# A change to a kernel

A Trainium2 kernel in raw Bass. Each change is traced through the code before it is run; then its result is given, and at the end why.

## The inputs

From the reference program:

~~~python
D_MODEL = 1024
BATCH = 1
SEQ = 512
DEPTH = 1
D_MIX = D_MODEL
GDN_HEADS = 4
GDN_DK = 128
GDN_DV = 128
GDN_QK = GDN_HEADS * GDN_DK
GDN_V = GDN_HEADS * GDN_DV
GDN_CONV = 4
GDN_CHUNK = 64
CF_CH = D_MIX - GDN_V
CF_KERNEL = 31
N_EXPERTS = 32
TOP_K = 4
D_FF = D_MODEL
SWIGLU_LIMIT = 7.0
SWIGLU_ALPHA = 1.702
MOE_BLOCK = 128
NORM_EPS = 1e-6
OFF_Q = 0
OFF_K = OFF_Q + GDN_QK
OFF_V = OFF_K + GDN_QK
OFF_Z = OFF_V + GDN_V
OFF_B = OFF_Z + GDN_V
OFF_A = OFF_B + GDN_HEADS
OFF_CF = OFF_A + GDN_HEADS
IN_COLS = OFF_CF + 2 * CF_CH
kernel_name = "hybrid_gdn_conformer_moe_block"
_drawn_inputs = setup_inputs
def setup_inputs(seed: int = 0) -> dict:
    key = jax.random.key(seed)
    ks = jax.random.split(key, 20)
    f32 = jnp.float32
    nrm = lambda k, shape, sc: jax.random.normal(k, shape, f32) * sc
    return {
        "x": jax.random.normal(ks[0], (BATCH, SEQ, D_MODEL), f32),
        "attn_norm_w": 1.0 + nrm(ks[1], (DEPTH, D_MODEL), 0.02),
        "w_in": nrm(ks[2], (DEPTH, D_MODEL, IN_COLS), D_MODEL ** -0.5),
        "gdn_conv_w": nrm(ks[3], (DEPTH, GDN_CONV, 2 * GDN_QK + GDN_V), GDN_CONV ** -0.5),
        "gdn_a_log": jnp.log(jax.random.uniform(ks[4], (DEPTH, GDN_HEADS), f32, 1.0, 16.0)),
        "gdn_dt_bias": nrm(ks[5], (DEPTH, GDN_HEADS), 0.1),
        "gdn_norm_w": 1.0 + nrm(ks[6], (DEPTH, GDN_DV), 0.02),
        "cf_dw_w": nrm(ks[7], (DEPTH, CF_KERNEL, CF_CH), CF_KERNEL ** -0.5),
        "cf_dw_b": nrm(ks[8], (DEPTH, CF_CH), 0.02),
        "cf_ln_w": 1.0 + nrm(ks[9], (DEPTH, CF_CH), 0.02),
        "cf_ln_b": nrm(ks[10], (DEPTH, CF_CH), 0.02),
        "w_out": nrm(ks[11], (DEPTH, D_MIX, D_MODEL), D_MIX ** -0.5),
        "ffn_norm_w": 1.0 + nrm(ks[12], (DEPTH, D_MODEL), 0.02),
        "w_router": nrm(ks[13], (DEPTH, D_MODEL, N_EXPERTS), D_MODEL ** -0.5),
        "b_router": nrm(ks[14], (DEPTH, N_EXPERTS), 0.01),
        "w_gate_up": nrm(ks[15], (DEPTH, N_EXPERTS, D_MODEL, 2 * D_FF), D_MODEL ** -0.5),
        "b_gate_up": nrm(ks[16], (DEPTH, N_EXPERTS, 2 * D_FF), 0.02),
        "w_down": nrm(ks[17], (DEPTH, N_EXPERTS, D_FF, D_MODEL), D_FF ** -0.5),
        "b_down": nrm(ks[18], (DEPTH, N_EXPERTS, D_MODEL), 0.02),
        "final_norm_w": 1.0 + nrm(ks[19], (D_MODEL,), 0.02),
    }
def setup_inputs(seed=0):
    import zlib
    import numpy as np
    out = dict(_drawn_inputs(seed))
    spreads = {}
    factors = {'gdn_dt_bias': 4.383, 'b_gate_up': 5.714, 'b_down': 6.606, 'final_norm_w': 2.831}
    for name, (base, spread) in spreads.items():
        noise = np.random.default_rng([zlib.crc32(name.encode()), seed]).standard_normal(out[name].shape)
        drawn = base * np.exp(spread * noise) if base else spread * noise
        out[name] = __import__('jax').numpy.asarray(drawn.astype(out[name].dtype))
    for name, factor in factors.items():
        out[name] = (out[name] * factor).astype(out[name].dtype)
    return out
~~~

## The kernel

This version passes the check below. Parts that the changes do not touch are left out, as marked.

~~~python
from contextlib import ExitStack
import concourse.bass as bass
from concourse import mybir
F32 = mybir.dt.float32
I32 = mybir.dt.int32
BF16 = mybir.dt.bfloat16
ALU = mybir.AluOpType
ACT = mybir.ActivationFunctionType
AX_X = mybir.AxisListType.X
P = 128
CHUNK = 64
TOP_K = 4
# ... lines 13 to 15 left out
GROUP = 32
GROUPS = 4
CAP = GROUP * GROUPS
STAGES = 4
def block_kernel(nc, x, attn_norm_w, w_in, gdn_conv_w, gdn_a_log, gdn_dt_bias, gdn_norm_w, cf_dw_w, cf_dw_b,
                 cf_ln_w, cf_ln_b, w_out, ffn_norm_w, w_router, b_router, w_gate_up, b_gate_up, w_down,
                 b_down, final_norm_w, out):
    _, SEQ, D = x.shape
# ... lines 24 to 29 left out
    E = w_router.shape[2]
    T = SEQ // P
    KC = D // P
    CT = CF // P
    TH = T * H
    HALF = D // 2
    QD = D // 4
# ... lines 37 to 40 left out
    SLOT = 2 * D
    NR_ROWS = SEQ
    PAST = 4 * SEQ
    ROUNDS_MAX = -(-SEQ // CAP)
# ... lines 45 to 49 left out
    with ExitStack() as ctx:
# ... lines 51 to 54 left out
        ring = sb("ring", 8 * SLOT)
        dslots = sb("dslots", 4 * SLOT)
        rows = sb("rows", T * D)
        hbuf = sb("hbuf", T * D)
        wq = sb("wq", 8 * 512)
# ... lines 60 to 66 left out
        ffnw = sb("ffnw", D)
# ... lines 68 to 70 left out
        idx = sb("idx", STAGES * GROUPS, I32)
        idx_in, idx_out = sb("idx_in", GROUPS, I32), sb("idx_out", GROUPS, I32)
# ... lines 73 to 77 left out
        def view(t, start, *dims):
            n = 1
            for d in dims:
                n *= d
            v = t[:, start:start + n]
            names = "abcd"[:len(dims)]
            if len(dims) > 1:
                v = v.rearrange(f"p ({' '.join(names)}) -> p {' '.join(names)}",
                                **{names[i]: dims[i] for i in range(1, len(dims))})
            return v
        xr = view(rows, 0, T, D)
# ... lines 89 to 91 left out
        x2 = view(hbuf, 0, T, D)
        wqT = view(wq, 0, H, 2 * T, P)
        bgu_rows = wq[0:E, 0:2 * D]
# ... lines 95 to 100 left out
        assert o0 <= 4 * SLOT
        xn = view(convbuf, 0, 2, D)
        thbuf = convbuf[:, 2 * (SEQ + CONV - 1):]
        o0 = 2 * D
# ... lines 105 to 109 left out
        xnT = [view(qkbuf, D * i, KC, P) for i in range(2)]
# ... lines 111 to 119 left out
        lmask = {s: consts[:, (8 + i) * P:(9 + i) * P] for i, s in enumerate(LEVELS)}
# ... lines 121 to 140 left out
        dtb, nA, bro = take(H), take(H), take(E)
        thb, beta, betah, ya, ym, ye, yl, gg = (take(T, H) for _ in range(8))
        gc, eg, ge, kts = (take(T, H) for _ in range(4))
        gtB = take(2, TH)
        rso, rsl = take(H), take(H)
        ss2, rstd2 = take(T), take(T)
        lg = take(E)
        m8, e4, pr4, sums = take(8), take(TOP_K), take(TOP_K), take(2)
        lgd, hits = take(E), take(E)
        pos = take(T, E)
        slot_gate = take(STAGES, GROUPS)
        rnd = take(8)
        rowf = take(GROUPS)
        fold = take(2 * H)
        leftf, cnt = take(E), take(E)
        assert off[0] <= 1600, off[0]
        Gm = view(kbg, 0, T, E)
        Gr = view(kbg, 2 * T * E + 8, T, E)
        Msk = kbg[:, T * E:T * E + T * E // 2].bitcast(BF16).rearrange("p (t e) -> p t e", t=T)
        i8 = kbg[:, 2 * T * E:2 * T * E + 8]
        S = view(sqbuf, 0, H, P)
        vn = view(sqbuf, SEQ, H, P)
        osb = [view(dslots, CT * (SEQ + PAD) + CT * SEQ + i * SEQ, H, P) for i in range(2)]
        osq = view(dslots, CT * (SEQ + PAD) + CT * SEQ + 2 * SEQ, H, P)
        mixT = [view(dslots, CT * (SEQ + PAD) + CT * SEQ + (3 + i) * SEQ, H, P) for i in range(2)]
        normrow = view(dslots, CT * (SEQ + PAD) + CT * SEQ + 5 * SEQ, P)
        router = take(KC, E)
        assert off[0] <= 2048, off[0]
        lgT = vbuf[:, 0:P]
        GT = vbuf[0:E, :]
        bdn = intra[0:E, 0:D]
        ab_sb = thbuf[:, 0:SEQ]
        prow = qkbuf[0:52, 0:CF]
        xg = view(wq, 0, GROUPS, QD)
        xT = view(wq, CAP * 8, GROUPS, KC * GROUP)
        hidT = view(wq, CAP * 16, GROUPS, 2, KC * GROUP)
        sg = view(zrows, 0, GROUPS, KC * GROUP)
        u2 = view(zrows, CAP * 8, GROUPS, KC * GROUP)
# ... lines 179 to 184 stand in the diff
        xn_dram = nc.dram_tensor("xn_rows", [NR_ROWS, D], F32, kind="Internal").ap()
        acc_dram = nc.dram_tensor("acc_rows", [NR_ROWS, D], F32, kind="Internal").ap()
        xn_q = xn_dram.rearrange("r (j n) -> (r j) n", j=4)
        acc_q = acc_dram.rearrange("r (j n) -> (r j) n", j=4)
        x_in = [sem(f"x_in{t}") for t in range(T)]
        xres_in = [sem(f"xres_in{t}") for t in range(T)]
        slot_in = [sem(f"slot_in{i}") for i in range(12)]
        param_in, gate_in, bias_in, late_in, wr_in = (sem(n) for n in
                                                      ("param_in", "gate_in", "bias_in", "late_in", "wr_in"))
        fin_in = [sem(f"fin_in{t}") for t in range(T)]
        acc_out, last_out = sem("acc_out"), sem("last_out")
        xn_out = [sem(f"xn_out{i}") for i in range(2)]
        act_self, dve_self, pool_self = sem("act_self"), sem("dve_self"), sem("pool_self")
        consts_ready, masks_ready = sem("consts_ready"), sem("masks_ready")
        params_turned, params_ready, bias_turned, bias_ready = (sem(n) for n in (
            "params_turned", "params_ready", "bias_turned", "bias_ready"))
        rstdx_ready, xs_ready, x_turned, h_act, h_dve = (sem(n) for n in (
            "rstdx_ready", "xs_ready", "x_turned", "h_act", "h_dve"))
        ab_done, ab_copied, ab_turned, g_ready, gsum_done, gc_ready = (sem(n) for n in (
            "ab_done", "ab_copied", "ab_turned", "g_ready", "gsum_done", "gc_ready"))
        cnt_read = sem("cnt_read")
        ab_dve, ab_act, ga_ready, fold_ready = sem("ab_dve"), sem("ab_act"), sem("ga_ready"), sem("fold_ready")
        proj_done, proj_act, proj_dve = (sem(n) for n in ("proj_done", "proj_act", "proj_dve"))
        conv_ready, tanh_ready, silu_ready, sq_ready = (sem(n) for n in (
            "conv_ready", "tanh_ready", "silu_ready", "sq_ready"))
        ssum_done, rs_ready, norm_ready = sem("ssum_done"), sem("rs_ready"), sem("norm_ready")
        gcb_done, kk_done, qk_done, kv_turned = (sem(n) for n in ("gcb_done", "kk_done", "qk_done", "kv_turned"))
        diff_ready, dec_ready, dmask_ready, egb_ready = (sem(n) for n in (
            "diff_ready", "dec_ready", "dmask_ready", "egb_ready"))
        a_ready, in_ready, kv_ready, qd_ready = (sem(n) for n in ("a_ready", "in_ready", "kv_ready", "qd_ready"))
        p_done, p_ready, xx_done, xx_ready = (sem(n) for n in ("p_done", "p_ready", "xx_done", "xx_ready"))
        uw_done, uw_ready = sem("uw_done"), sem("uw_ready")
        cacc_ready, mean_done, xc_ready, csq_ready, var_done, crs_ready, cy_ready, cth_ready, cmix_ready = (
            sem(n) for n in ("cacc_ready", "mean_done", "xc_ready", "csq_ready", "var_done", "crs_ready",
                             "cy_ready", "cth_ready", "cmix_ready"))
        ws_done, vn_ready, su_done, s_ready, o_done, o_copied = (sem(n) for n in (
            "ws_done", "vn_ready", "su_done", "s_ready", "o_done", "o_copied"))
        osq_ready, oss_ready, ors_ready, mix_ready, mix_turned, mixT_ready = (sem(n) for n in (
# ... lines 223 to 230 left out
        hot_ready, idx_done, idx_ready, gathered, xt_ready = (sem(n) for n in (
            "hot_ready", "idx_done", "idx_ready", "gathered", "xt_ready"))
        gu_used, hid_ready, g2_ready, sg_ready, act_ready = (sem(n) for n in (
            "gu_used", "hid_ready", "g2_ready", "sg_ready", "act_ready"))
        d_used, y_ready, scattered, y_last = sem("d_used"), sem("y_ready"), sem("scattered"), sem("y_last")
        d_last = [sem(f"d_last{g}") for g in range(GROUPS)]
        fss_ready, fin_ready, pool_step, landed = (sem(n) for n in ("fss_ready", "fin_ready", "pool_step",
                                                                    "landed"))
# ... lines 239 to 266 left out
        LAST_ORDER = (0, 2, 3, 1)
# ... lines 268 to 275 left out
        def unit_ap(u):
            return view(ring, (u % 8) * SLOT, KC, 256) if u < NU - 2 else view(ring, (u % 8) * SLOT, 4, 512)
        def tokens_left(engine, i):
            return engine.value_load(left[0:1, bass.ds(i, 1)], min_val=0, max_val=SEQ)
# ... lines 280 to 287 left out
        def _(sp):
            sp.dma_start(xr[:, 0, :], x2d[0:P, :]).then_inc(x_in[0], 16)
            for i, v in enumerate((cf_dw_b, cf_ln_w, cf_ln_b)):
# ... lines 291 to 296 left out
            for u in range(NU):
# ... lines 298 to 304 left out
                sp.dma_start(unit_ap(u), src).then_inc(slot_in[u % 8], 16)
            for i in range(4):
                sp.wait_ge(proj_done, LAST_TILE[4 + i] + 1)
                sp.dma_start(view(ring, (4 + i) * SLOT, 2, D), wout[:, 2 * i:2 * i + 2, :]).then_inc(
                    slot_in[4 + i], 16)
            def gate_up(i, c):
                e = i % E
                src = w_gate_up[0, e].rearrange("(p c) n -> p c n", c=KC)[:, c, :]
                sp.dma_start(view(ring, c * SLOT, SLOT), src).then_inc(slot_in[c], 16)
            def down_rows(e, u):
                return w_down[0, e].rearrange("(p c) n -> p c n", c=KC)[:, 2 * u:2 * u + 2, :]
            def down(i, u):
                e = i % E
                sp.dma_start(view(dslots, u * SLOT, 2, D), down_rows(e, u)).then_inc(slot_in[8 + u], 16)
# ... lines 319 to 327 left out
            for u in range(4):
                if u == 2:
                    sp.wait_ge(gathered, 16 * GROUPS)
# ... lines 331 to 336 left out
            with sp.Fori(2, m + 2) as i:
# ... lines 338 to 343 left out
            for u in range(4):
                sp.wait_ge(gu_used, m * KC + (KC + 2 * u + 2))
                sp.dma_start(view(ring, u * SLOT, 2, D), down_rows(E - 1, u)).then_inc(slot_in[u], 16)
            sp.wait_ge(scattered, m * (16 * GROUPS) + 32 * GROUPS)
# ... lines 348 to 355 left out
        def _(pool):
# ... lines 357 to 393 left out
            own.mark(nc.gpsimd.iota(thr, pattern=[[CAP, ROUNDS_MAX - 1]], base=CAP, channel_multiplier=0,
# ... lines 395 to 397 left out
            own.mark(nc.gpsimd.iota(view(slot_no, 0, GROUPS, 4, GROUP),
                                    pattern=[[GROUP, GROUPS], [0, 4], [1, GROUP]], base=1, channel_multiplier=0,
                                    allow_small_or_imprecise_dtypes=True))
            for j in range(4):
                a = GROUP * j
                own.settle()
                own.mark(nc.gpsimd.memset(past[a:a + GROUP, :], float(PAST + j)))
# ... lines 405 to 427 left out
            pool.wait_ge(xc_ready, CT)
            for j in range(CT):
                nc.gpsimd.tensor_tensor(ubuf[:, j, 0:SEQ], cacc[:, j, :], cacc[:, j, :], ALU.mult).then_inc(
                    csq_ready, 1)
            for t in range(T):
                pool.wait_ge(o_copied, 2 * t + 2)
                if t >= 1:
                    pool.wait_ge(oss_ready, t)
                nc.gpsimd.tensor_tensor(osq, osb[t % 2], osb[t % 2], ALU.mult).then_inc(osq_ready, 1)
            tgv = view(tg, 0, T, E, 5)
            def split(t):
                g, r = Gm[:, t, :], Gr[:, t, :]
                part = lambda k: tgv[:, t, :, k:k + 1].rearrange("p e o -> p (e o)")
                pool.wait_ge(gm_ready, t + 1)
                own.mark(nc.gpsimd.tensor_copy(part(2), g))
                own.settle()
                own.mark(nc.gpsimd.tensor_tensor(r, g, part(2), ALU.subtract))
                own.settle()
                own.mark(nc.gpsimd.tensor_copy(part(3), r))
                own.settle()
                own.mark(nc.gpsimd.tensor_tensor(r, r, part(3), ALU.subtract))
                own.settle()
                nc.gpsimd.tensor_copy(part(4), r).then_inc(tg_ready, 1)
            for t in range(T):
                if t == T - 1:
                    split(t - 1)
                pool.wait_ge(xn_ready, t + 1)
                pool.dma_start(xn_dram[t * P:(t + 1) * P, :], xn[:, t % 2, :]).then_inc(xn_out[t % 2], 16)
                if 1 <= t < T - 1:
                    split(t - 1)
            split(T - 1)
            for i in range(2):
                pool.wait_ge(xn_out[i], 16 * T // 2)
            def fetch_rows(now, stage, copies):
                nc.gpsimd.tensor_copy(now[:, :], idx[:, bass.ds(stage * GROUPS, GROUPS)]).then_inc(rows_known, 1)
                pool.wait_ge(rows_known, copies)
                pool.sem_inc(pool_step, 1)
            def gather(g):
# ... lines 466 to 475 stand in the diff
            def full_or_idle(i, full, empty):
                tokens = tokens_left(pool, i)
                with pool.If(tokens > 2 * GROUP):
                    full(2)
                    with pool.If(tokens > 3 * GROUP):
                        full(3)
                    with pool.Else():
                        empty(3)
                with pool.Else():
                    empty(2)
                    empty(3)
            pool.wait_ge(idx_ready, 1)
            fetch_rows(idx_in, 0, 1)
            for g in range(GROUPS):
                gather(g)
            for t in range(T):
                pool.wait_ge(acc_ready, t + 1)
                pool.dma_start(acc_dram[t * P:(t + 1) * P, :], x2[:, t, :]).then_inc(acc_out, 16)
            pool.wait_ge(idx_ready, 2)
            pool.wait_ge(xt_ready, 1)
            fetch_rows(idx_in, 1, 2)
            for g in range(GROUPS):
                gather(g)
            pool.wait_ge(acc_out, 16 * T)
            pool.wait_ge(route_ready, 1)
            m = visits_less_two(pool)
            pool.sem_inc(landed, 1)
            pool.wait_ge(idx_ready, 3)
            pool.wait_ge(xt_ready, 2)
# ... lines 505 to 511 stand in the diff
                fetch_rows(idx_in, (i + 2) % STAGES, i * 2 + 2)
                for g in range(2):
                    gather(g)
                full_or_idle(i + 2, gather, lambda g: idle(g - 2, gathered))
                pool.wait_ge(y_ready, i + 1)
                pool.sem_inc(pool_step, 1)
                fetch_rows(idx_out, (i - 1) % STAGES, i * 2 + 3)
                for g in range(2):
                    scatter(g)
# ... lines 521 to 532 stand in the diff
            own = Own(act, act_self)
            A = nc.scalar.activation
            act.preload_act_table_set("natural_log_exp_and_others")
            act.dma_start(prow[0:TAPS, :], cf_dw_w[0]).then_inc(param_in, 16)
            act.dma_start(wab, win[:, :, OFF_BA:OFF_BA + 2 * H]).then_inc(gate_in, 16)
            act.dma_start(dtb, gdn_dt_bias[0:1, :].to_broadcast([P, H])).then_inc(gate_in, 16)
            act.dma_start(nA, gdn_a_log[0:1, :].to_broadcast([P, H])).then_inc(gate_in, 16)
            act.wait_ge(consts_ready, 1)
            for t in range(T):
                act.wait_ge(x_in[t], 16)
                own.mark(A(zrows[:, (t % 2) * D:(t % 2) * D + D], xr[:, t, :], ACT.Square,
                           accum_out=ssx[:, t:t + 1]))
                own.settle()
                own.mark(A(rstdx[:, t:t + 1], ssx[:, t:t + 1], ACT.Ln, bias=epst, scale=1.0 / D))
                own.settle()
                A(rstdx[:, t:t + 1], rstdx[:, t:t + 1], ACT.Exp, scale=-0.5).then_inc(rstdx_ready, 1)
            act.dma_start(bgu_rows, b_gate_up[0]).then_inc(bias_in, 16)
            act.dma_start(router, w_router[0].rearrange("(c p) e -> p c e", p=P)).then_inc(wr_in, 16)
            act.dma_start(bro, b_router[0:1, :].to_broadcast([P, E])).then_inc(wr_in, 16)
            act.dma_start(ffnw[:, :], ffn_norm_w[0:1, :].to_broadcast([P, D])).then_inc(wr_in, 16)
            act.wait_ge(params_ready, 1)
            for c in range(0, KC, 2):
                act.wait_ge(x_turned, c + 1)
                A(hT[:, c, :], bank[c][:, :], ACT.Copy, scale=PT[:, c % CT, 46 + c // CT:47 + c // CT]
                  ).then_inc(h_act, 1)
            act.wait_ge(ab_done, 1)
            A(ab_sb, bank[3][:, :], ACT.Copy).then_inc(ab_copied, 1)
            act.wait_ge(ab_turned, 1)
            act.wait_ge(gate_in, 48)
            act.wait_ge(ab_dve, 1)
            A(thb, view(bank[4], 0, T, 2 * H)[:, :, 0:H], ACT.Tanh, scale=0.5).then_inc(ab_act, 1)
            act.preload_act_table_set("natural_log_exp_and_others")
            own.mark(A(nA, nA, ACT.Exp))
            own.mark(A(ye, ya, ACT.Exp, scale=-1.0))
            own.settle()
            A(yl, ye, ACT.Ln, bias=one1).then_inc(ab_act, 1)
            act.wait_ge(gsum_done, 1)
            act.wait_ge(gc_ready, 1)
# ... lines 571 to 573 left out
            def tile_copy(s):
# ... lines 575 to 583 left out
                elif kind == "qkv":
# ... lines 585 to 588 left out
                    A(preb[i % 2][:, CONV - 1:], bank_of(s)[:, :], ACT.Copy).then_inc(proj_act, 1)
# ... lines 590 to 617 left out
            def gdn(h, k):
# ... lines 619 to 627 left out
                if k == GDN_STEPS - 1:
                    act.wait_ge(uw_done, h + 1)
                    A(uval[:, h, :, :], view(bank[3], 0, T, P), ACT.Copy).then_inc(uw_ready, 1)
                    w = view(bank[4], 0, T, 2, CHUNK)
                    d = wqT[:, h, :, :].rearrange("p (t f) c -> p t f c", f=2)
                    A(d[:, :, 0, 0:CHUNK], w[:, :, 0, :], ACT.Copy).then_inc(uw_ready, 1)
                    A(d[:, :, 1, CHUNK:P], w[:, :, 1, :], ACT.Copy).then_inc(uw_ready, 1)
            for s in range(NT + 1):
# ... lines 636 to 645 left out
                if s == 5:
                    act.wait_ge(bias_turned, 1)
                    A(bgu.rearrange("p a b -> p (a b)"), bank[5][:, :], ACT.Copy).then_inc(bias_ready, 1)
# ... lines 649 to 658 left out
            def o_copy(n):
# ... lines 660 to 664 left out
                A(osb[t % 2][b:b + CHUNK, :, :], view(bank[3 + n % 2], 0, H, P)[ob:ob + CHUNK, :, :],
                  ACT.Copy).then_inc(o_copied, 1)
# ... lines 667 to 673 left out
            def mixT_copy(t):
# ... lines 675 to 677 left out
                A(mixT[t % 2], view(bank[6], 0, H, P), ACT.Copy).then_inc(mixT_ready, 1)
            def x2_square(t):
                act.wait_ge(x2_ready, t + 1)
                own.mark(A(zrows[:, 0:D], x2[:, t, :], ACT.Square, accum_out=ss2[:, t:t + 1]))
                own.settle()
            def x2_rstd(t):
                own.mark(A(rstd2[:, t:t + 1], ss2[:, t:t + 1], ACT.Ln, bias=epst, scale=1.0 / D))
                own.settle()
                A(rstd2[:, t:t + 1], rstd2[:, t:t + 1], ACT.Exp, scale=-0.5).then_inc(rstd2_ready, 1)
            def xnT_copy(t):
# ... lines 688 to 690 left out
                ins = A(xnT[t % 2][:, 0:4, :], view(bank[3], 0, 4, P), ACT.Copy)
                if t < T - 1:
                    ins = A(xnT[t % 2][:, 4:8, :], view(bank[4], 0, 4, P), ACT.Copy)
                ins.then_inc(xnT_ready, 1)
            def lgT_copy(t):
# ... lines 696 to 698 left out
                A(lgT, bank[5][:, 0:P], ACT.Copy).then_inc(lgT_copied, 1)
# ... lines 700 to 725 left out
            x2_rstd(0)
            xnT_copy(0)
            x2_square(1)
            x2_rstd(1)
            mixT_copy(3)
            lgT_copy(0)
            x2_square(2)
            x2_rstd(2)
            xnT_copy(1)
            top_exp(0)
            lgT_copy(1)
            xnT_copy(2)
            top_exp(1)
            lgT_copy(2)
            top_exp(2)
            x2_square(3)
            xnT_copy(3)
            x2_rstd(3)
            lgT_copy(3)
            top_exp(3)
            act.wait_ge(gt_done, 1)
            A(GT, bank[7][0:E, :], ACT.Copy).then_inc(gt_copied, 1)
            act.wait_ge(route_ready, 1)
            m = visits_less_two(act)
            def results(stage):
                gates = slot_gate.rearrange("p s g -> p (s g)")
                for g in range(GROUPS):
                    ins = A(yb[:, g, :], bank[4 + g // 2][:, (g % 2) * QD:(g % 2 + 1) * QD], ACT.Copy,
                            scale=gates[:, bass.ds(stage * GROUPS + g, 1)])
                ins.then_inc(y_ready, 1)
            def sigmoid_gate(visit):
                act.wait_ge(g2_ready, visit)
                A(sg, g2, ACT.Sigmoid, scale=ALPHA).then_inc(sg_ready, 1)
            act.sem_inc(y_ready, 1)
            sigmoid_gate(1)
            with act.Fori(1, m + 2) as i:
                sigmoid_gate(i + 1)
# ... lines 763 to 772 stand in the diff
            act.preload_act_table_set("natural_log_exp_and_others")
            for t in range(T):
                act.wait_ge(fin_in[t], 16)
                A(zrows[:, (t % 2) * D:(t % 2 + 1) * D], fin[:, t, :], ACT.Square, accum_out=ssx[:, t:t + 1]
                  ).then_inc(fss_ready, 1)
                act.wait_ge(fss_ready, 3 * t + 1)
                A(ssx[:, t:t + 1], ssx[:, t:t + 1], ACT.Ln, bias=epst, scale=1.0 / D).then_inc(fss_ready, 1)
                act.wait_ge(fss_ready, 3 * t + 2)
                A(rstdx[:, t:t + 1], ssx[:, t:t + 1], ACT.Exp, scale=-0.5).then_inc(fss_ready, 1)
        @block.vector
        def _(dve):
            own = Own(dve, dve_self)
            V = nc.vector
            bcm = lambda m: m.rearrange("p (o c) -> p o c", o=1).to_broadcast([P, T, P])
            dve.wait_ge(consts_ready, 1)
            V.tensor_reduce(fold, ident.rearrange("p (j k) -> p k j", j=4)[:, 0:2 * H, :], AX_X, ALU.add
                            ).then_inc(fold_ready, 1)
            dve.wait_ge(params_turned, 1)
            own.mark(V.tensor_copy(PT[:, :, 0:50], view(bank[3], 0, CT, 64)[:, :, 0:50]))
            own.settle()
            own.mark(V.tensor_scalar(PT[:, :, 0:TAPS], PT[:, :, 0:TAPS], 0.5, None, ALU.mult))
            own.mark(V.tensor_scalar(PT[:, :, 32:34], PT[:, :, 32:34], 0.5, None, ALU.mult))
            own.settle()
            dve.sem_inc(params_ready, 1)
            for t in range(T):
                dve.wait_ge(rstdx_ready, t + 1)
                V.tensor_scalar(xr[:, t, :], xr[:, t, :], rstdx[:, t:t + 1], None, ALU.mult).then_inc(xs_ready, 1)
            for c in range(1, KC, 2):
                dve.wait_ge(x_turned, c + 1)
                V.tensor_scalar(hT[:, c, :], bank[c][:, :], PT[:, c % CT, 46 + c // CT:47 + c // CT], None,
                                ALU.mult).then_inc(h_dve, 1)
            dve.wait_ge(ab_turned, 1)
            dve.wait_ge(gate_in, 48)
            own.mark(V.tensor_tensor(ym, view(bank[4], 0, T, 2 * H)[:, :, H:2 * H],
                                     dtb.rearrange("p (o h) -> p o h", o=1).to_broadcast([P, T, H]), ALU.add))
            own.settle()
            V.scalar_tensor_tensor(out=ya, in0=ym, scalar=-1.0, in1=ym, op0=ALU.mult, op1=ALU.max
                                   ).then_inc(ab_dve, 1)
# ... lines 811 to 826 left out
            dve.sem_inc(gc_ready, 1)
# ... lines 828 to 835 left out
            def taps(n, j_max):
                for _ in range(n):
# ... lines 838 to 850 left out
                    if k == TAPS - 1:
                        own.settle()
                        dve.sem_inc(cacc_ready, 1)
# ... lines 854 to 895 left out
            def level(h, s):
                dve.wait_ge(p_done, 5 * h + LEVELS.index(s))
                V.tensor_tensor(Pm, view(bank[5], 0, T, P), bcm(lmask[s]), ALU.mult).then_inc(p_ready, 1)
            def level_x(h, s):
                k = LEVELS.index(s)
# ... lines 901 to 905 left out
            def gdn(h, k):
# ... lines 907 to 916 left out
                if k == 1:
# ... lines 918 to 926 left out
                    dve.sem_inc(qd_ready, 1)
# ... lines 928 to 946 left out
                if k == 3:
# ... lines 948 to 953 left out
                    dve.sem_inc(kv_ready, 1)
# ... lines 955 to 1045 left out
            def residual(t):
# ... lines 1047 to 1050 left out
                own.mark(V.tensor_tensor(x2[:, t, HALF:D], pair[1][:, :], x2[:, t, HALF:D], ALU.add))
                own.settle()
                dve.sem_inc(x2_ready, 1)
# ... lines 1054 to 1061 left out
            def route(t):
# ... lines 1063 to 1075 left out
                dve.sem_inc(mx_ready, 1)
# ... lines 1077 to 1115 left out
            for t in range(T):
                own.mark(V.memset(tgv[:, t * E:(t + 1) * E, 0:1], float(4 * t * P - PAST)))
# ... lines 1118 to 1122 left out
            dve.sem_inc(tg_ready, 1)
# ... lines 1124 to 1142 left out
            def hot(e):
                for t in range(T):
                    V.tensor_scalar(ohv[:, t, :], slot_no[:, :], pos[:, t, bass.ds(e, 1)], None,
                                    ALU.is_equal).then_inc(hot_ready, 1)
            def lower(e):
                V.tensor_scalar(pos[:, :, bass.ds(e, 1)], pos[:, :, bass.ds(e, 1)], float(-CAP), None,
                                ALU.add).then_inc(hot_ready, 1)
            def xt_turn(visit):
                dve.wait_ge(gathered, visit * (16 * GROUPS))
# ... lines 1152 to 1154 left out
            STEPS_IDX = 3
            def numbers(base, stage):
# ... lines 1157 to 1164 left out
                mk(V.tensor_reduce(gates[:, bass.ds(stage * GROUPS, GROUPS)], ps[:, :, 2:5], AX_X, ALU.add))
                dve.wait_ge(s, c)
                mk(V.tensor_scalar(idx[:, bass.ds(stage * GROUPS, GROUPS)], rowf, past, None, ALU.add))
                dve.wait_ge(s, c)
                dve.sem_inc(idx_ready, 1)
# ... lines 1170 to 1172 left out
            dve.sem_inc(cnt_read, 1)
# ... lines 1174 to 1176 left out
            numbers(own.n, 0)
# ... lines 1178 to 1185 left out
            for r in range(ROUNDS_MAX):
                own.settle()
                own.mark(V.tensor_scalar(leftf, cnt, float(-r * CAP), 0.0, ALU.add, ALU.max))
# ... lines 1189 to 1192 left out
            dve.sem_inc(route_ready, 1)
# ... lines 1194 to 1197 left out
            for t in range(T):
# ... lines 1199 to 1201 left out
                V.tensor_tensor(x2[:, t, HALF:D], pair[1][:, :], x2[:, t, HALF:D], ALU.add
                                ).then_inc(acc_ready, 1)
            dve.wait_ge(idx_done, 2)
            numbers(own.n, 1)
# ... lines 1206 to 1211 left out
            numbers(own.n, 2)
            own.n += STEPS_IDX
            hot(3)
            dve.wait_ge(hot_ready, 4 * T + 3)
            lower(3)
            def hid_turn(visit):
                dve.wait_ge(gu_used, visit * KC)
                for g in range(GROUPS):
                    V.transpose(hidT[:, g, :, :].rearrange("p h (c s) -> p h c s", c=KC),
                                bank[g][:, :].rearrange("p (h r c) -> p h c r", h=2, c=KC)).then_inc(hid_ready, 1)
            def act_part(e, visit, base):
                s = own.s
                c = base
                dve.wait_ge(hid_ready, visit * GROUPS)
                def biased(out, half):
                    bias = bgu[:, half * KC:(half + 1) * KC, bass.ds(e, 1)]
                    bias = bias.rearrange("p b o -> p (b o)").rearrange("p (b o) -> p b o", o=1)
                    for g in range(GROUPS):
                        V.tensor_tensor(out[:, g, :].rearrange("p (b s) -> p b s", b=KC),
                                        hidT[:, g, half, :].rearrange("p (b s) -> p b s", b=KC),
                                        bias.to_broadcast([P, KC, GROUP]), ALU.add).then_inc(s, 1)
                biased(g2, 0)
                c = c + GROUPS
                dve.wait_ge(s, c)
                V.tensor_scalar(g2, g2, LIMIT, None, ALU.min).then_inc(g2_ready, 1)
                biased(u2, 1)
                c = c + GROUPS
                dve.wait_ge(s, c)
                V.tensor_scalar(u2, u2, LIMIT, -LIMIT, ALU.min, ALU.max).then_inc(s, 1)
                c = c + 1
                dve.wait_ge(sg_ready, visit)
                V.tensor_tensor(g2, g2, sg, ALU.mult).then_inc(s, 1)
                c = c + 1
                dve.wait_ge(s, c)
                dve.wait_ge(d_used, visit * 4)
                flat = lambda v: v.rearrange("p g n -> p (g n)")
                V.scalar_tensor_tensor(out=flat(actT), in0=flat(u2), scalar=1.0, in1=flat(g2), op0=ALU.add,
                                       op1=ALU.mult).then_inc(act_ready, 1)
            STEPS_ACT = 2 * GROUPS + 2
            LOOP_OWN = STEPS_IDX + STEPS_ACT
            hid_turn(1)
# ... lines 1253 to 1259 stand in the diff
                numbers(base, (i + 2) % STAGES)
                e3 = (i + 3) % E
                hot(e3)
                dve.wait_ge(hot_ready, (i + 4) * (T + 1) - 1)
                lower(e3)
# ... lines 1265 to 1270 stand in the diff
                V.scalar_tensor_tensor(out=fin[:, t, :], in0=fin[:, t, :], scalar=rstdx[:, t:t + 1], in1=finw,
                                       op0=ALU.mult, op1=ALU.mult).then_inc(fin_ready, 1)
        @block.tensor
        def _(pe):
            M = nc.tensor.matmul
            TR = nc.tensor.transpose
            pe.wait_ge(consts_ready, 1)
            pe.wait_ge(param_in, 112)
            for j in range(CT):
                ins = TR(view(bank[3], 0, CT, 64)[:, j, 0:50], prow[0:50, j * P:(j + 1) * P], ident[0:50, 0:50])
            ins.then_inc(params_turned, 1)
            for t in range(T):
                pe.wait_ge(xs_ready, t + 1)
                if t == 0:
                    pe.wait_ge(params_ready, 1)
                for c in range(KC):
                    ins = TR(bank[c][:, t * P:(t + 1) * P], xr[:, t, c * P:(c + 1) * P], ident)
                    if t == T - 1:
                        ins.then_inc(x_turned, 1)
            pe.wait_ge(h_act, KC // 2)
            pe.wait_ge(h_dve, KC // 2)
            pe.wait_ge(gate_in, 48)
            for r in range(2):
                for j in range(4):
                    c = 4 * r + j
                    ins = M(bank[3][GROUP * j:GROUP * j + 2 * H, :], wab[:, c, :], hT[:, c, :], start=(r == 0),
                            stop=(r == 1), skip_group_check=True)
            ins.then_inc(ab_done, 1)
            def bias_turn():
                pe.wait_ge(bias_in, 16)
                for j in range(2 * KC):
                    cols = bgu_rows.rearrange("e (h p c) -> e h c p", h=2, c=KC)[:, j // KC, j % KC, :]
                    ins = TR(view(bank[5], 0, 2 * KC, E)[:, j, :], cols, ident[0:E, 0:E])
                ins.then_inc(bias_turned, 1)
            def gates(k):
                if k == 0:
                    pe.wait_ge(ab_copied, 1)
                    pe.wait_ge(fold_ready, 1)
# ... lines 1309 to 1332 left out
            def proj(s, c):
# ... lines 1334 to 1336 left out
                if kind == "z":
                    u = NU - 2 + c // 4
                    pe.wait_ge(slot_in[u % 8], 32)
                    ins = M(bank_of(s)[:, :], hT[:, c, a * P:(a + 1) * P], unit_ap(u)[:, c % 4, :],
                            start=(c == 0), stop=(c == KC - 1))
                else:
                    u, half = UNIT_OF[s]
                    pe.wait_ge(slot_in[u % 8], 16 * (u // 8 + 1))
# ... lines 1345 to 1420 left out
            for s in range(NT):
                h, steps = gdn_of(s)
                at = AT[steps[0]] if steps else ()
                for c in range(KC):
# ... lines 1425 to 1434 left out
                    for n, a in enumerate(at):
# ... lines 1436 to 1483 left out
            def outp(t, k0, k1):
                pair = PAIRS[t % 2]
                for k in range(k0, k1):
# ... lines 1487 to 1490 left out
                    if k == 0 and t == 0:
                        pe.wait_ge(cmix_ready, CT)
                        pe.wait_ge(crs_ready, 1)
                        for i in range(4):
                            pe.wait_ge(slot_in[4 + i], 32)
# ... lines 1496 to 1498 left out
                    w = view(ring, (4 + c // 2) * SLOT, 2, D)[:, c % 2, half * HALF:(half + 1) * HALF]
# ... lines 1500 to 1593 left out
            def idx_mm(e, hot_wait):
                pe.wait_ge(hot_ready, hot_wait)
                for g in range(GROUPS):
                    for t in range(T):
                        ins = M(bank[6][:, 5 * g:5 * g + 5], ohv[:, t, g, :],
                                tgv[:, t, bass.ds(e, 1), :].rearrange("p o c -> p (o c)"),
# ... lines 1600 to 1621 left out
            pe.sem_inc(d_used, 4)
            def gu_mm(c, g):
                w = view(ring, c * SLOT, 2, D)
                for j in range(4):
                    ins = M(bank[g][GROUP * j:GROUP * (j + 1), :], xT[:, g, c * GROUP:(c + 1) * GROUP],
                            w[:, :, j * QD:(j + 1) * QD], start=(c == 0), stop=(c == KC - 1))
                return ins
            def gate_up(i, first=False):
                tokens = tokens_left(pe, i)
                for c0 in range(0, KC, 2):
                    pe.wait_ge(slot_in[c0], i * 16 + 48)
                    pe.wait_ge(slot_in[c0 + 1], i * 16 + 48)
                    with pe.If(tokens > 2 * GROUP):
                        for c in (c0, c0 + 1):
                            gu_mm(c, 2)
                        with pe.If(tokens > 3 * GROUP):
# ... lines 1638 to 1646 left out
                    if first and c0 == 6:
                        pe.wait_ge(idx_ready, 2)
                        idx_mm(2, 3 * T + 2)
                    if not first and c0 == 4:
                        pe.wait_ge(idx_ready, i + 2)
                        idx_mm((i + 2) % E, (i + 3) * (T + 1) - 1)
            def down_mm(u, g):
                w = view(dslots, u * SLOT, 2, D)
                for cc in range(2):
                    c = 2 * u + cc
                    for j in range(4):
                        b, col = bank[4 + g // 2], (g % 2) * QD
                        ins = M(b[GROUP * j:GROUP * (j + 1), col:col + QD],
                                actT[:, g, c * GROUP:(c + 1) * GROUP],
                                w[:, cc, j * QD:(j + 1) * QD],
                                start=(c == 0 and g % 2 == 0), stop=(c == KC - 1),
                                skip_group_check=True)
                return ins
            def down(i, tokens):
                for u in range(4):
                    pe.wait_ge(slot_in[8 + u], i * 16 + 16)
                    with pe.If(tokens > 2 * GROUP):
                        down_mm(u, 2)
                        with pe.If(tokens > 3 * GROUP):
                            down_mm(u, 3)
                    down_mm(u, 0)
                    down_mm(u, 1).then_inc(d_used, 1)
            pe.wait_ge(xt_ready, 1)
            pe.wait_ge(acc_ready, T)
            gate_up(0, first=True)
            with pe.Fori(1, m + 2) as i:
                pe.wait_ge(hid_ready, i * GROUPS)
                pe.wait_ge(xt_ready, i + 1)
                gate_up(i)
                pe.wait_ge(act_ready, i)
                pe.wait_ge(y_ready, i)
                tokens = tokens_left(pe, i - 1)
                down(i - 1, tokens)
# ... lines 1685 to 1711 stand in the diff
def kernel(**inputs):
    import numpy as _np
    import concourse.bacc as _bacc
    from concourse import mybir as _mybir
    from concourse.bass_utils import run_bass_kernel_spmd as _run
    nc = _bacc.Bacc("TRN2", target_bir_lowering=False, num_devices=1)
    arrays, args = {}, []
    for name in _INS:
        a = _np.ascontiguousarray(inputs[name])
        arrays[f"in_{name}_dram"] = a
        args.append(nc.dram_tensor(f"in_{name}_dram", a.shape, _mybir.dt.from_np(a.dtype), kind="ExternalInput").ap())
    shape = tuple(inputs['x'].shape)
    args.append(nc.dram_tensor("out_0_dram", shape, _mybir.dt.float32, kind="ExternalOutput").ap())
    block_kernel(nc, *args)
    r = _run(nc, [arrays], core_ids=[0])
    return r.results[0]["out_0_dram"]
~~~

## The check

Each version is built for the chip and then run in the instruction-level simulator with its race detector on. The run must end, and the outputs must be finite and agree with the reference within bounds. A version can fail by a data race, a semaphore race, a deadlock, NaN or inf, wrong values, a read of memory that it has not written, or a refusal by the build. The simulator fills memory that was never written with NaN and refuses most reads of bytes that still belong to an earlier tile. The race detector takes semaphore waits and drains, with what follows from them, as order. Queue order serves between TensorE's matmuls and transposes, except in the row-tile case below; on another engine it does not order a compute instruction's write after an earlier compute instruction's read, whatever the distance. It also counts as data races, when nothing orders them, two engines on one PSUM bank and 32-partition quadrant, reads included; two matmuls from different row tiles of one tiling mode into one bank and quadrant; and two Pool instructions in which different Q7 cores both read or both write the same 16 partitions, the cores being counted from each operand's start partition. A wait on an engine's compute instruction covers its earlier compute instructions. Most reads of SBUF or PSUM bytes last written under another tensor's name are refused, padding included.

## Change 1, to the kernel above

~~~diff
--- before.py
+++ after.py
@@ -179,6 +179,7 @@
         g2 = view(intra, 0, GROUPS, KC * GROUP)
         actT = view(intra, CAP * 8, GROUPS, KC * GROUP)
         yb = view(rows, 0, GROUPS, QD)
+        y_end = view(wq, CAP * 16, GROUPS, QD)
         finw = rows[:, D:2 * D]
         fin = view(hbuf, 0, T, D)
         bank = [ctx.enter_context(nc.psum_tensor(f"bank{i}", [P, 512], F32)) for i in range(8)]
@@ -466,10 +467,10 @@
                 pool.indirect_dma_start(out=xg[:, g, :], out_offset=None, in_=xn_q,
                                         in_offset=bass.IndirectOffsetOnAxis(ap=idx_in[:, g:g + 1], axis=0),
                                         bounds_check=PAST - 1, oob_is_err=False).then_inc(gathered, 16)
-            def scatter(g):
+            def scatter(g, numbers=idx_out, y=yb):
                 pool.indirect_dma_start(out=acc_q,
-                                        out_offset=bass.IndirectOffsetOnAxis(ap=idx_out[:, g:g + 1], axis=0),
-                                        in_=yb[:, g, :], in_offset=None, bounds_check=PAST - 1,
+                                        out_offset=bass.IndirectOffsetOnAxis(ap=numbers[:, g:g + 1], axis=0),
+                                        in_=y[:, g, :], in_offset=None, bounds_check=PAST - 1,
                                         oob_is_err=False, compute_op=ALU.add).then_inc(scattered, 16)
             def idle(k, done):
                 pool.dma_start(spare[0:1, k * H:(k + 1) * H], gdn_dt_bias[0:1, :]).then_inc(done, 16)
@@ -505,7 +506,7 @@
             fetch_rows(idx_in, 2, 3)
             for g in range(GROUPS):
                 gather(g)
-            with pool.Fori(1, m + 2) as i:
+            with pool.Fori(1, m + 1) as i:
                 pool.wait_ge(idx_ready, i + 3)
                 pool.wait_ge(xt_ready, i + 2)
                 pool.sem_inc(pool_step, 1)
@@ -521,12 +522,22 @@
                 full_or_idle(i - 1, scatter, lambda g: idle(g, scattered))
                 pool.wait_ge(scattered, i * (16 * GROUPS))
                 pool.sem_inc(landed, 1)
-            fetch_rows(idx_out, (E - 1) % STAGES, m * 2 + 6)
-            for n, g in enumerate(LAST_ORDER):
-                pool.wait_ge(y_last, n + 1)
+            fetch_rows(idx_out, (E - 2) % STAGES, m * 2 + 4)
+            pool.wait_ge(gathered, m * (16 * GROUPS) + 48 * GROUPS)
+            pool.sem_inc(pool_step, 1)
+            fetch_rows(idx_in, (E - 1) % STAGES, m * 2 + 5)
+            pool.wait_ge(y_ready, m + 2)
+            pool.sem_inc(pool_step, 1)
+            for g in range(2):
+                scatter(g)
+            full_or_idle(m, scatter, lambda g: idle(g, scattered))
+            def last_scatter(g):
+                pool.wait_ge(y_last, LAST_ORDER.index(g) + 1)
                 pool.sem_inc(pool_step, 1)
-                scatter(g)
-            pool.wait_ge(gathered, m * (16 * GROUPS) + 64 * GROUPS)
+                scatter(g, idx_in, y_end)
+            last_scatter(0)
+            full_or_idle(m + 1, last_scatter, lambda g: idle(g, scattered))
+            last_scatter(1)
             pool.wait_ge(scattered, m * (16 * GROUPS) + 32 * GROUPS)
         @block.scalar
         def _(act):
@@ -763,10 +774,9 @@
                 act.wait_ge(d_used, i * 4 + 4)
                 act.wait_ge(landed, i)
                 results((i - 1) % STAGES)
-            act.wait_ge(landed, m + 2)
             for g in LAST_ORDER:
                 act.wait_ge(d_last[g], 1)
-                A(yb[:, g, :], bank[g][:, 0:QD], ACT.Copy,
+                A(y_end[:, g, :], bank[g][:, 0:QD], ACT.Copy,
                   scale=slot_gate[:, (E - 1) % STAGES, g:g + 1]).then_inc(y_last, 1)
             act.dma_start(finw, final_norm_w.rearrange("(o d) -> o d", o=1).to_broadcast([P, D])).then_inc(
                 late_in, 16)
@@ -1253,7 +1263,7 @@
             xt_turn(2)
             act_part(0, 1, own.n)
             own.n += STEPS_ACT
-            with dve.Fori(1, m + 2) as i:
+            with dve.Fori(1, m + 1) as i:
                 base = (i - 1) * LOOP_OWN + own.n
                 dve.wait_ge(idx_done, i + 3)
                 dve.wait_ge(rows_known, i * 2 + 1)
@@ -1265,6 +1275,8 @@
                 hid_turn(i + 1)
                 xt_turn(i + 2)
                 act_part(i % E, i + 1, base + STEPS_IDX)
+            hid_turn(m + 2)
+            act_part(E - 1, m + 2, m * LOOP_OWN + own.n)
             dve.wait_ge(late_in, 32)
             for t in range(T):
                 dve.wait_ge(fss_ready, 3 * t + 3)
@@ -1685,27 +1697,36 @@
             pe.wait_ge(act_ready, m + 2)
             pe.wait_ge(y_ready, m + 2)
             tokens = tokens_left(pe, m + 1)
-            for u in range(4):
-                pe.wait_ge(slot_in[u], m * 16 + 80)
-            def last_down(g):
-                for c in range(KC):
-                    w = view(ring, (c // 2) * SLOT, 2, D)[:, c % 2, :]
+            def last_down(u, g):
+                w = view(ring, u * SLOT, 2, D)
+                for cc in range(2):
+                    c = 2 * u + cc
                     for j in range(4):
                         ins = M(bank[g][GROUP * j:GROUP * (j + 1), 0:QD],
                                 actT[:, g, c * GROUP:(c + 1) * GROUP],
-                                w[:, j * QD:(j + 1) * QD], start=(c == 0), stop=(c == KC - 1))
-                ins.then_inc(d_last[g], 1)
-            last_down(0)
+                                w[:, cc, j * QD:(j + 1) * QD], start=(c == 0), stop=(c == KC - 1))
+                if u == 3:
+                    ins.then_inc(d_last[g], 1)
+            for u in range(3):
+                pe.wait_ge(slot_in[u], m * 16 + 80)
+                last_down(u, 0)
+                last_down(u, 1)
+                with pe.If(tokens > 2 * GROUP):
+                    last_down(u, 2)
+                    with pe.If(tokens > 3 * GROUP):
+                        last_down(u, 3)
+            pe.wait_ge(slot_in[3], m * 16 + 80)
+            last_down(3, 0)
             with pe.If(tokens > 2 * GROUP):
-                last_down(2)
+                last_down(3, 2)
                 with pe.If(tokens > 3 * GROUP):
-                    last_down(3)
+                    last_down(3, 3)
                 with pe.Else():
                     pe.sem_inc(d_last[3], 1)
             with pe.Else():
                 pe.sem_inc(d_last[2], 1)
                 pe.sem_inc(d_last[3], 1)
-            last_down(1)
+            last_down(3, 1)
 _INS = ['x', 'attn_norm_w', 'w_in', 'gdn_conv_w', 'gdn_a_log', 'gdn_dt_bias', 'gdn_norm_w', 'cf_dw_w', 'cf_dw_b',
         'cf_ln_w', 'cf_ln_b', 'w_out', 'ffn_norm_w', 'w_router', 'b_router', 'w_gate_up', 'b_gate_up', 'w_down',
         'b_down', 'final_norm_w']
~~~

### Trace

1. Hunks in order.
 - `y_end` is a new view of `wq` at CAP*16, [GROUPS, QD].
 - `scatter` takes the row numbers and source as arguments.
 - The Pool loop now ends at trip m instead of m+1.
 - Pool tail: fetches into `idx_out` and `idx_in`, scatters visit m, then visit m+1 from `y_end`. Semaphores `rows_known`, `gathered`, `scattered`, `y_ready`, `y_last`, `pool_step`.
 - ACT tail drops `wait_ge(landed, m + 2)` and writes `y_end`.
 - The DVE loop also loses a trip, with `hid_turn(m + 2)` and `act_part(E - 1, ...)` placed after it.
 - PE tail: the last down product goes unit by unit into banks 0 to 3, `d_last`.

2. Who else owns the bytes of `y_end`? CAP*16 = 2048 and 4*256 = 1024 columns, so 2048..3071 of `wq` (4096 wide). `hidT` starts at 2048 too. Its last reader is `biased(u2, 1)` in `act_part(E - 1, m + 2, ...)`, which precedes `act_ready` = m+2. PE does `pe.wait_ge(act_ready, m + 2)` before the products that raise `d_last[g]`, and ACT waits for `d_last[g]` before writing. The name underneath stays `wq`, and all four groups are written under it before any scatter reads. Closed by the `act_ready` to `d_last` chain. `xg` (columns 0..1023) and `xT` (1024..2047) do not overlap it.

3. Loop counts on Pool. Gathers before the loop cover visits 0, 1, 2; trip i gathers visit i+2. Trip 1: visit 3; trip m: visit m+2. Total 64*(m+3), and the tail waits for m*64 + 48*4 = 64*(m+3). `rows_known`: 3 before the loop, trip 1 waits for 4 and 5, trip m for 2m+2 and 2m+3, tail 2m+4 and 2m+5. Consistent.

4. Does the shorter DVE loop starve anyone? `idx_ready` is 3+m after trip m. Pool trip m asks m+3; PE trip m+1 asks i+2 = m+3. `hot_ready` ends at (m+4)*(T+1), and PE trip m+1 asks (m+4)*(T+1)-1. `xt_ready` ends at m+2, PE trip m+1 asks m+2. `hid_ready` from trips to m gives 4*(m+1), exactly what PE trip m+1 asks. `gu_used` for `hid_turn(m + 2)` is (m+2)*8, supplied by `gate_up(m+1)`. `d_used` is 4 + 4*(m+1) = (m+2)*4, as `act_part` asks. No count is short.

5. DVE self counts: trip m uses base (m-1)*LOOP_OWN + own.n; the tail starts at m*LOOP_OWN + own.n, immediately after STEPS_IDX + STEPS_ACT increments. That agrees with the absence of a further `numbers` call. `bass.ds(E - 1, 1)` takes an int as the call with e = 0 does.

6. Stages. The final visit is m+1 and uses stage (E-1)%4 = 3, so m has stage 2 = (E-2)%4, taking the whole rounds implied by the old constant. `numbers` last writes stage (m+2)%4 = 0. Neither stage 2 nor 3 is overwritten before the tail reads it, and `slot_gate` stage 3 is likewise safe for ACT.

7. `landed`: 1 before the loop and one per trip, so m+1. ACT trip m+1 waits for m+1, which means visit m-1 has finished reading `yb`. ACT then writes `yb` for visit m and brings `y_ready` to m+2, which the Pool tail awaits. ACT's tail no longer touches `yb`, so dropping the wait is harmless for that buffer.

8. `idx_out` is refilled after `pool.wait_ge(scattered, i * (16 * GROUPS))` at i = m, so scatter m-1 has read it. `idx_in` is refilled after all gathers are complete. Both reuses have a completion wait.

9. PE tail. Banks 0 to 3 were last read by `hid_turn(m + 2)`, before `act_ready`. Each group has its own bank and starts only at c = 0; interleaving groups cannot clear another's bits because the banks differ. The full and idle branches raise `d_last[2]` and `d_last[3]` once each. For an idle group ACT reads old data from a bank PE no longer writes. `w[:, cc, j*QD:(j+1)*QD]` has the same address as the old slice. Sound.

10. `scattered` total: 64m from the loop, 64 from visit m, 64 from visit m+1, equal to m*64 + 32*4. SP's wait and Pool's last wait are met only when everything has landed.

11. What separates visit m's scatters from visit m+1's? In the loop each trip ends with `pool.wait_ge(scattered, i * (16 * GROUPS))`. The tail issues `scatter(0)`, `scatter(1)`, `full_or_idle(m, ...)`, then `last_scatter(0)`, whose wait is `y_last` >= 1, with the `pool_step` increment after it. `y_last` derives from ACT after `d_last[g]`, from PE after `act_ready`, `y_ready`, `slot_in`. PE's `y_ready` m+2 is raised before visit m is even scattered. None of these depends on `scattered` above 64m. The removed `act.wait_ge(landed, m + 2)` carried exactly that dependency, because old trip m+1 raised `landed` only after the full count.

12. Do the two visits touch common bytes? Both use `compute_op=ALU.add` into `acc_q`. With top-4 of 32 experts over 512 tokens, around six tokens are expected to hold both experts 30 and 31, so their rows appear in both. The Trainium skill's DMA page says DMAs through one engine or queue are not ordered in their writes, and that an accumulate reads its destination then writes later with nothing holding the bytes, so a completion semaphore is needed.

13. A second meeting point: `idle(g, scattered)` writes `spare[0:1, g*H:(g+1)*H]`. A visit averages 512*4/32 = 64 tokens; more than 96 is rare, so `empty(3)` is likely in both m and m+1, two DMAs writing the same `spare` bytes with no wait between. Gather idles use k = 0, 1 and are separate.

14. Could Pool queue order serve? Both are DMAs, and issue order is not completion order for them. The time gap through the last products may let the numbers come out right, but the race detector takes semaphore waits as order, and none exists here.

15. Weighing: counts, views and PSUM use hold. The unordered accumulates of visits m and m+1 in `acc_q`, with the repeated `spare` write, are the fault expected on every schedule. Lost additions would be possible only if the transfers truly overlap, so the forecast is a reported data race.

Verdict before the run: it fails with a data race (chance of passing: 13 in 100).

### Result

The version failed with a data race.

~~~text
RaceCondition: Single-core race (core 0)
READ(acc_rows) without proper synchronization with prior op WRITE(acc_rows) that updates scattered to 1936, but this READ only waited on scattered >= 1920. Both are SDMA packets (numbered per (queue, engine) ring, over the whole run, in the order their producers registered them): prior is packet #260 on SWDGE queue 0 (qPoolDynamic) engine 1; current is packet #264 on SWDGE queue 0 (qPoolDynamic) engine 0: different SDMA engines of one queue, and nothing but a waited semaphore orders packets across engines. Remedy: wait the earlier DMA's semaphore before issuing the later one, or keep every pac [cut]
Prior Instruction I-694 :  PL DMACopy out=[dt.float32@acc_rows_set:[[256, 2048], [1, 256]]] in=[dt.float32@rows_set:[[4096, 128], [1, 256]], dt.int32@idx_out_set:[[4, 128], [1, 1]], R[Pool_val_2047_692]] queue=qPoolDynamic mode=Copy oob_is_err=False cce_op=AluOpType.add single_packet=False ant_dge_precooked=False  update:S[scattered]+=16
Current Instruction I-732 :  PL DMACopy out=[dt.float32@acc_rows_set:[[256, 2048], [1, 256]]] in=[dt.float32@wq_set+2048:[[4096, 128], [1, 256]], dt.int32@idx_in_set:[[4, 128], [1, 1]], R[Pool_val_2047_730]] queue=qPoolDynamic mode=Copy oob_is_err=False cce_op=AluOpType.add single_packet=False ant_dge_precooked=False  update:S[scattered]+=16
~~~

## Trying a fix

Step 11 found this. With m = 30, the WRITE, I-694 from `rows`, raises `scattered` to 1936; the READ, I-732 from `y_end` in `wq`, follows only the loop's wait for 1920. The remedy line is cut. A wait for visit m's full count also covers step 13's `spare` writes.

~~~diff
--- before.py
+++ after.py
@@ -532,4 +532,5 @@
                 scatter(g)
             full_or_idle(m, scatter, lambda g: idle(g, scattered))
+            pool.wait_ge(scattered, m * (16 * GROUPS) + 16 * GROUPS)
             def last_scatter(g):
                 pool.wait_ge(y_last, LAST_ORDER.index(g) + 1)
~~~

Visit m always adds 64, whichever branches run, so the wait ends at 1984 before any accumulate or idle of visit m+1 is issued. Those later increments are ordered after the wait, and visit m's DMAs need nothing from the last visit, so no cycle arises. `y_end`, the separate row numbers and the shorter loops stay. The remaining risk is a second fault in the rewritten tails that this race hid; the counts recounted there agree. Chance of passing: 89 in 100.

The patched version passed the check.

The run confirms that one completion wait closes the fault, and that no second fault stood behind it in this check; the patched version was not run on a chip. The patch cures the fault. It gives up only the overlap of visit m's landing scatters with the issue of the last visit's. The separate `y_end` buffer stays, so ACT may still write there meanwhile. The step 13 `spare` writes were never reported or tested alone.

## Why change 1 failed

The deciding rule is in the Trainium skill's DMA page: an accumulate reads its destination and writes it later, and a write that lands in between is lost. Neither one ring nor different engines order its read after an earlier DMA's write; a wait for that DMA's full completion count does.

In the kernel before, Pool itself waited in trip m+1 for 64·(m+1), before its tail issued any scatter and before it raised `landed`. ACT's `landed, m + 2` wait also held back the last results. A token routed to both experts could lose one addition on a chip (not run).

The trace in hindsight. Step 11 decided it, with step 12 supplying the skill's rule. Step 11 credits only ACT's removed wait, though: the removed Pool trip m+1 held the same count on the issuing engine itself, so the old order did not rest on `landed` alone.

Step 2 is false where it says "all four groups are written under it before any scatter reads": `last_scatter(0)` waits only for `y_last` >= 1, when group 0 alone is sure to be written. Each scatter waits for its own group's place in `LAST_ORDER`, so the conclusion holds.

Step 13's repeated `spare` write rests on estimated token counts and is not in the message. The patched version's passing run fits the closed counts in steps 3 to 5 and 10.

To carry over. When the last trip of a loop of accumulating scatters is peeled off and given its own source buffer, check that a full-count completion wait still separates the two visits' scatters, since a separate source does nothing for the shared destination.
